# A change to a kernel

A Trainium2 kernel in Tile for eight cores. Each change is traced through the code before it is run; then its result is given, and at the end why.

## The inputs

From the reference program:

~~~python
D_MODEL = 1024
BATCH = 1
SEQ = 512
DEPTH = 1
D_MIX = D_MODEL
POOL_WIDTH = D_MIX // 4
POOL_WINDOWS = (2, 4, 8, 16)
POOL_GROUP = POOL_WIDTH // len(POOL_WINDOWS)
ATT_WIDTH = D_MIX - POOL_WIDTH
HEAD_DIM = 64
N_ATT_HEADS = ATT_WIDTH // HEAD_DIM
DILATED_GROUPS = ((128, 1), (512, 4), (2048, 16))
ATT_BLOCK = 128
N_BUCKETS = 32
MAX_DISTANCE = 2048
N_EXPERTS = 32
TOP_K = 4
D_FF = D_MODEL
SWIGLU_LIMIT = 7.0
SWIGLU_ALPHA = 1.702
MOE_BLOCK = 128
RMS_EPS = 1e-5
NEG_INF = -1e30
kernel_name = 'hybrid_pool_dilated_attn_moe'
_drawn_inputs = setup_float32
def setup_float32(seed: int = 0) -> dict:
    key = jax.random.key(0)
    ks = jax.random.split(key, 16)
    f32 = jnp.float32
    n_in = POOL_WIDTH + 3 * ATT_WIDTH
    nrm = lambda k, shape, scale: jax.random.normal(k, shape, f32) * scale
    return {
        'x': jax.random.normal(ks[0], (BATCH, SEQ, D_MODEL), f32),
        'norm1_g': 1.0 + nrm(ks[1], (DEPTH, D_MODEL), 0.05),
        'w_in': nrm(ks[2], (DEPTH, D_MODEL, n_in), D_MODEL ** -0.5),
        'pool_w': nrm(ks[3], (DEPTH, len(POOL_WINDOWS), POOL_GROUP, POOL_GROUP), POOL_GROUP ** -0.5),
        'pool_scale': 1.0 + nrm(ks[4], (DEPTH, POOL_WIDTH), 0.1),
        'rel_bias': nrm(ks[5], (N_BUCKETS, N_ATT_HEADS), 0.5),
        'w_out': nrm(ks[6], (DEPTH, D_MIX, D_MODEL), D_MIX ** -0.5),
        'norm2_g': 1.0 + nrm(ks[7], (DEPTH, D_MODEL), 0.05),
        'router_w': nrm(ks[8], (DEPTH, D_MODEL, N_EXPERTS), D_MODEL ** -0.5),
        'router_b': nrm(ks[9], (DEPTH, N_EXPERTS), 0.01),
        'w_gate_up': nrm(ks[10], (DEPTH, N_EXPERTS, D_MODEL, 2 * D_FF), D_MODEL ** -0.5),
        'b_gate_up': nrm(ks[11], (DEPTH, N_EXPERTS, 2 * D_FF), 0.02),
        'w_down': nrm(ks[12], (DEPTH, N_EXPERTS, D_FF, D_MODEL), D_FF ** -0.5),
        'b_down': nrm(ks[13], (DEPTH, N_EXPERTS, D_MODEL), 0.02),
        'final_g': 1.0 + nrm(ks[14], (D_MODEL,), 0.05),
    }
def setup_float32(seed=0):
    import zlib
    import numpy as np
    out = dict(_drawn_inputs(seed))
    spreads = {}
    factors = {'b_gate_up': 5.538, 'b_down': 6.299}
    for name, (base, spread) in spreads.items():
        noise = np.random.default_rng([zlib.crc32(name.encode()), seed]).standard_normal(out[name].shape)
        drawn = base * np.exp(spread * noise) if base else spread * noise
        out[name] = __import__('jax').numpy.asarray(drawn.astype(out[name].dtype))
    for name, factor in factors.items():
        out[name] = (out[name] * factor).astype(out[name].dtype)
    return out
def setup_inputs():
    return {k: jnp.asarray(v).astype(jnp.bfloat16) for k, v in setup_float32(0).items()}
~~~

## The kernel

This version passes the check below.

~~~python
import math
from contextlib import ExitStack
import ml_dtypes
import numpy as np
import concourse.bass as bass
import concourse.tile as tile
from concourse import mybir
BF = mybir.dt.bfloat16
F32 = mybir.dt.float32
HF = mybir.dt.float16
ALU = mybir.AluOpType
ACT = mybir.ActivationFunctionType
AX = mybir.AxisListType
G8 = [list(range(8))]
CORES = ("core_a", "core_b", "hbm")
CAP = 96
EPS = 1e-5
NEG = -30000.0
WBUFS = 13
DEPTH = 4
BUCKET_STARTS = [*range(16), 16, 22, 30, 40, 54, 73, 99, 134, 182, 246, 332, 450]
def input_shard_spec():
    return {
        "w_gate_up": (None, CORES, None, None),
        "b_gate_up": (None, CORES, None),
        "w_down": (None, CORES, None, None),
    }
def _bf(a):
    return np.asarray(a, np.float32).astype(ml_dtypes.bfloat16)
def _bias_rows():
    m = np.zeros((34, 640), np.float32)
    for j in range(639):
        delta = 511 - j
        if delta < 0:
            m[32, j] = NEG
            continue
        bucket = max(b for b, s in enumerate(BUCKET_STARTS) if s <= delta)
        m[bucket, j] = 1.0
        mult = (delta <= 128) + (delta % 4 == 0) + (delta % 16 == 0)
        if mult == 0:
            m[32, j] = NEG
        else:
            hi = float(_bf(math.log(mult)))
            m[32, j] = hi
            m[33, j] = math.log(mult) - hi
    return _bf(m)
def _pool_bands():
    out = np.zeros((8, 128, 3, 128), np.float32)
    for c in range(8):
        w = (2, 4, 8, 16)[c // 2]
        for s in range(128):
            for t in range(128):
                if 0 <= t - s < w:
                    out[c, s, 0, t] = 1.0 / min(t + 1, w)
                    out[c, s, 1, t] = 1.0 / w
                if t == s:
                    out[c, s, 0, t] -= 1.0
                    out[c, s, 1, t] -= 1.0
                if t + 128 - s < w:
                    out[c, s, 2, t] = 1.0 / w
    return _bf(out)
def _const_bf():
    eye = np.eye(128, dtype=np.float32)
    tri = np.zeros((128, 128), np.float32)
    one = np.zeros((128, 128), np.float32)
    for k in range(64):
        one[k, :] = 1.0
        for m in range(128):
            tri[k, m] = 1.0 if k < m % 64 else 0.0
    iota = np.broadcast_to(np.arange(1, CAP + 1, dtype=np.float32)[None], (128, CAP))
    return _bf(np.concatenate([eye, tri, one, iota], axis=1))
def kernel(tc, ins, outs):
    with ExitStack() as es:
        _Kernel(tc, ins, outs, es).run()
class _Kernel:
    def __init__(self, tc, ins, outs, es):
        self.tc, self.nc, self.ins, self.out = tc, tc.nc, ins, outs[0]
        self.pool = es.enter_context(tc.sbuf_pool(name="main", bufs=1))
        self.wp = es.enter_context(tc.sbuf_pool(name="wts", bufs=1))
        self.psp = es.enter_context(tc.psum_pool(name="ps", bufs=8))
        self.drp = es.enter_context(tc.tile_pool(name="dr", bufs=1, space=bass.MemoryType.DRAM))
    def T(self, shape, dt, name, **kw):
        return self.pool.tile(shape, dt, name=name, **kw)
    def PS(self, dt=F32):
        return self.psp.tile([128, 512 if dt == F32 else 1024], dt, tag="ps", name="ps")
    def run(self):
        with self.tc.manual_schedule(engines={mybir.EngineType.PE, mybir.EngineType.SP}):
            self.body()
    def exchange(self, dst, src, **pattern):
        tc = self.tc
        with tc.collective(replica_groups=G8, shared_outs=[dst], sems=1) as cc:
            (s0,) = cc.sems
            inc = cc.remote_dma_broadcast_einops(dst, src, remote_sem=s0, **pattern)
            cc.wait_inc(s0, inc, acquire=[dst])
    def weights(self, upto):
        nc, tc, ins = self.nc, self.tc, self.ins
        while self.wslot < min(upto, 24):
            i = self.wslot
            self.wslot += 1
            if i < 16:
                e, k2 = divmod(i, 4)
                t = self.wp.tile([128, 2, 2, 1024], BF, tag="w", bufs=WBUFS, name="gu")
                for kk in range(2):
                    k = 2 * k2 + kk
                    self.gu[e, k] = t[:, kk].rearrange("p a b -> p (a b)")
                    for half in range(2):
                        self.wdma(t[:, kk, half, :], ins["w_gate_up"][0, e, k * 128:(k + 1) * 128, half * 1024:(half + 1) * 1024])
            else:
                q, e2 = divmod(i - 16, 2)
                t = self.wp.tile([128, 2, 8, 256], BF, tag="w", bufs=WBUFS, name="wd")
                for ee in range(2):
                    e = 2 * e2 + ee
                    self.wd[q, e] = t[:, ee]
                    src = ins["w_down"][0, e].rearrange("(f p) c -> p f c", p=128)
                    for fh in range(2):
                        self.wdma(t[:, ee, 4 * fh:4 * fh + 4, :], src[:, 4 * fh:4 * fh + 4, q * 256:(q + 1) * 256])
    def wdma(self, dst, src):
        d = self.nc.sync.dma_start(out=dst, in_=src)
        if len(self.wq) >= DEPTH:
            self.tc.add_manual_dep(d.ins, self.wq[-DEPTH].name, mybir.DependencyInfo(mybir.DependencyClass.Sync, mybir.DependencyReason.DATA), reason="pace")
        self.wq.append(d.ins)
    def body(self):
        tc, nc, ins, out = self.tc, self.nc, self.ins, self.out
        T, PS = self.T, self.PS
        PE, DVE, SC, POOL, SP = nc.tensor, nc.vector, nc.scalar, nc.gpsimd, nc.sync
        self.wslot, self.gu, self.wd, self.wq = 0, {}, {}, []
        SLOW = dict(allow_slow_non_contiguous=True)
        cbf_d = nc.inline_tensor(_const_bf(), name="cbf")
        oh_d = nc.inline_tensor(_bias_rows(), name="onehot")
        band_d = nc.inline_tensor(_pool_bands(), name="bands")
        def ids(eng):
            pid = eng.partition_id()
            grp = eng.snap(pid // 2)
            odd = eng.snap(pid % 2)
            return pid, grp, odd, eng.snap(grp * 3 + odd * 2), eng.snap(grp * 3 + 1)
        wz = T([128, 512], BF, "wz")
        DVE.memset(wz[:], 0.0)
        mhalf = T([128, 1], F32, "mhalf")
        POOL.memset(mhalf[:], -0.5)
        cbf = T([128, 128 * 3 + CAP], BF, "cbf_s")
        SC.dma_start(out=cbf[:], in_=cbf_d[:, :])
        rowsb = T([80, 128], BF, "rowsb")
        SC.dma_start(out=rowsb[0:8, :], in_=ins["norm1_g"][0].rearrange("(k p) -> k p", p=128))
        xall = T([128, 4, 1024], BF, "xall", tag="s2")
        for i in range(4):
            SP.dma_start(out=xall[:, i, :], in_=ins["x"][0, i * 128:(i + 1) * 128, :])
        ident, tri, ones, iota = cbf[:, 0:128], cbf[:, 128:256], cbf[:, 256:384], cbf[:, 384:384 + CAP]
        wraw = T([128, 8, 416], BF, "wraw", tag="s4")
        win = ins["w_in"][0].rearrange("(k p) c -> p k c", p=128)
        pid, grp, odd, hA, hB = ids(SP)
        for o, src, n in ((0, hA * 64 + 256, 64), (64, hB * 64 + 256, 64), (128, hA * 64 + 1024, 64), (192, hB * 64 + 1024, 64),
                          (256, hA * 64 + 1792, 64), (320, hB * 64 + odd * 32 + 1792, 32), (352, grp * 64, 64)):
            SP.dma_start(out=wraw[:, :, o:o + n], in_=win[:, :, bass.ds(src, n)])
        ppid, pgrp, podd, pA, pB = ids(POOL)
        relc = T([32, 2], BF, "relc")
        POOL.dma_start(out=relc[:, 0:1], in_=ins["rel_bias"][:, bass.ds(pA, 1)], **SLOW)
        POOL.dma_start(out=relc[:, 1:2], in_=ins["rel_bias"][:, bass.ds(pB, 1)], **SLOW)
        oh = T([34, 640], BF, "oh")
        POOL.dma_start(out=oh[:], in_=oh_d[:, :])
        identh = T([128, 128], HF, "identh")
        DVE.tensor_copy(identh[:], ident)
        pwarm = PS()
        for _ in range(11):
            PE.matmul(pwarm[:], wz[:, 0:128], wz[:], start=True, stop=True)
        g1c = T([128, 8], F32, "g1c")
        prow = PS(BF)
        PE.transpose(prow[:, 0:8], rowsb[0:8, :], ident[0:8, 0:8])
        DVE.tensor_copy(g1c[:], prow[:, 0:8])
        hT = T([128, 8, 512], HF, "hT", tag="s1")
        for i in range(4):
            junk = T([128, 1024], BF, "junk", bufs=1)
            ss = T([128, 1], F32, "ss", bufs=4)
            SC.activation(junk[:], xall[:, i, :], ACT.Square, accum_out=ss[:])
            ms = T([128, 1], F32, "ms", bufs=4)
            POOL.tensor_scalar(ms[:], ss[:], 1.0 / 1024.0, EPS, op0=ALU.mult, op1=ALU.add)
            rs = T([128, 1], F32, "rs", bufs=4)
            POOL.tensor_tensor(rs[:], ms[:], mhalf[:], op=ALU.pow)
            hn = T([128, 1024], HF, "hn", bufs=2)
            DVE.tensor_scalar(hn[:], xall[:, i, :], rs[:], None, op0=ALU.mult)
            ps = PS(HF)
            for k in range(8):
                PE.transpose(ps[:, k * 128:(k + 1) * 128], hn[:, k * 128:(k + 1) * 128], identh[:])
            pv = ps[:].rearrange("p (k t) -> p k t", k=8)
            DVE.tensor_copy(hT[:, 0:4, i * 128:(i + 1) * 128], pv[:, 0:4, :])
            SC.copy(hT[:, 4:8, i * 128:(i + 1) * 128], pv[:, 4:8, :])
        rows2 = T([72, 128], BF, "rows2")
        band = T([128, 3, 128], BF, "band")
        POOL.dma_start(out=band[:], in_=band_d[bass.ds(ppid, 1)].rearrange("a p b t -> p (a b) t"))
        plw = T([64, 32], BF, "plw")
        POOL.dma_start(out=plw[:], in_=ins["pool_w"][0][bass.ds(pgrp, 1), :, bass.ds(podd * 32, 32)].rearrange("a p d -> p (a d)"), **SLOW)
        pscb = T([128, 1], BF, "pscb")
        DVE.memset(pscb[:], 1.0)
        POOL.dma_start(out=pscb[96:128, :], in_=ins["pool_scale"][0, bass.ds(ppid * 32, 32)].rearrange("(p a) -> p a", a=1), **SLOW)
        psc = T([128, 1], F32, "psc")
        DVE.tensor_copy(psc[:], pscb[:])
        wh = T([128, 8, 416], HF, "wh", tag="s5")
        for o, n in ((0, 256), (256, 160)):
            for k in range(8):
                DVE.tensor_scalar(wh[:, k, o:o + n], wraw[:, k, o:o + n], g1c[:, k:k + 1], None, op0=ALU.mult)
        tab = []
        for h in range(2):
            lw = T([34, 128], BF, f"lw{h}")
            DVE.memset(lw[:], 1.0)
            DVE.tensor_copy(lw[0:32, :], relc[:, h:h + 1].to_broadcast([32, 128]))
            wide = T([128, 640], HF, f"wide{h}")
            for c0, n in ((0, 512), (512, 128)):
                ps = PS()
                PE.matmul(ps[:, :n], lw[:], oh[:, c0:c0 + n], start=True, stop=True)
                SC.copy(wide[:, c0:c0 + n], ps[:, :n])
            dr = self.drp.tile([128, 640], HF, name=f"drt{h}")
            POOL.dma_start(out=dr[:], in_=wide[:])
            tb = T([128, 512], HF, f"tab{h}")
            POOL.dma_start(out=tb[:], in_=bass.AP(tensor=dr[:].tensor, offset=127, ap=[[639, 128], [1, 512]]))
            tab.append(tb)
        wo = T([128, 8, 1024], BF, "wo", tag="s3")
        wod = ins["w_out"][0]
        wo2 = wod[256:1024, :].rearrange("(p h c) n -> h c p n", p=4, h=3, c=64)
        wos = wo[:].rearrange("q (p o) n -> q p o n", o=2)
        SP.dma_start(out=wos[0:64, :, 0, :], in_=wo2[0])
        SP.dma_start(out=wos[0:64, :, 1, :], in_=wo2[2])
        SP.dma_start(out=wos[64:96, :, 0, :], in_=wo2[1, 0:32])
        SP.dma_start(out=wos[64:96, :, 1, :], in_=wo2[1, 32:64])
        SP.dma_start(out=wo[96:128, :, :], in_=wod[0:256, :].rearrange("(r c) n -> c r n", c=32))
        self.weights(WBUFS)
        xo = T([128, 512], BF, "xo")
        g2b = T([128, 512], BF, "g2b")
        gfb = T([128, 512], BF, "gfb")
        for h in range(2):
            hs = slice(64 * h, 64 * h + 64)
            cs = slice(512 * h, 512 * h + 512)
            POOL.dma_start(out=xo[hs, :], in_=ins["x"][0, bass.ds(ppid * 64, 64), cs])
            POOL.dma_start(out=g2b[hs, :], in_=ins["norm2_g"][0, cs].partition_broadcast(64))
        rw = T([128, 8, 32], BF, "rw")
        POOL.dma_start(out=rows2[64:72, :], in_=ins["norm2_g"][0].rearrange("(k p) -> k p", p=128))
        POOL.dma_start(out=rows2[0:64, :], in_=ins["b_gate_up"][0].rearrange("e (f p) -> (e f) p", p=128))
        POOL.dma_start(out=rw[:], in_=ins["router_w"][0].rearrange("(k p) e -> p k e", p=128))
        rb = T([128, 32], BF, "rb")
        POOL.dma_start(out=rb[:], in_=ins["router_b"][0].partition_broadcast(128))
        bdn = T([32, 1024], BF, "bdn")
        POOL.dma_start(out=bdn[:], in_=ins["b_down"][0])
        for h in range(2):
            POOL.dma_start(out=gfb[64 * h:64 * h + 64, :], in_=ins["final_g"][512 * h:512 * h + 512].partition_broadcast(64))
        qs = T([128, 512], BF, "qs")
        ks = T([128, 512], BF, "ks")
        psq, psk = PS(), PS()
        for k in range(8):
            PE.matmul(psq[:], wh[:, k, 0:128], hT[:, k, :], start=k == 0, stop=k == 7)
        SC.activation(qs[:], psq[:], ACT.Copy, scale=0.125)
        for k in range(8):
            PE.matmul(psk[:], wh[:, k, 128:256], hT[:, k, :], start=k == 0, stop=k == 7)
        DVE.tensor_copy(ks[:], psk[:])
        vu = T([128, 4, 160], HF, "vu")
        for ih in range(2):
            ps = PS()
            for ii in range(2):
                i = 2 * ih + ii
                for k in range(8):
                    PE.matmul(ps[:, ii * 160:ii * 160 + 160], hT[:, k, i * 128:(i + 1) * 128], wh[:, k, 256:416], start=k == 0, stop=k == 7)
            (DVE.tensor_copy if ih else SC.copy)(vu[:, 2 * ih:2 * ih + 2, :], ps[:, 0:320].rearrange("p (a b) -> p a b", a=2))
        mix = PS()
        items = [(i, h) for i in range(4) for h in range(2)]
        st = {}
        def scores(n):
            i, h = items[n]
            w = 128 * (i + 1)
            rows = slice(64 * h, 64 * h + 64)
            ps = PS()
            PE.matmul(ps[:, :w], qs[rows, i * 128:(i + 1) * 128], ks[rows, 0:w], start=True, stop=False)
            PE.matmul(ps[:, :w], identh[:], tab[h][:, 384 - 128 * i:512], start=False, stop=True)
            nm = T([128, 1], F32, "nm", bufs=4)
            DVE.tensor_reduce(nm[:], ps[:, :w], AX.X, ALU.max, negate=True)
            pr = T([128, 512], HF, "pr", bufs=4)
            ll = T([128, 1], F32, "ll", bufs=4)
            SC.activation(pr[:, :w], ps[:, :w], ACT.Exp, bias=nm[:], accum_out=ll[:])
            rl = T([128, 1], F32, "rl", bufs=4)
            DVE.reciprocal(rl[:], ll[:])
            DVE.tensor_scalar(pr[:, :w], pr[:, :w], rl[:], None, op0=ALU.mult)
            st[n] = pr
        def transposes(n):
            i, h = items[n]
            w = 128 * (i + 1)
            pr = st[n]
            pt = PS(HF)
            for j in range(i + 1):
                PE.transpose(pt[:, j * 128:(j + 1) * 128], pr[:, j * 128:(j + 1) * 128], identh[:])
            pts = T([128, 512], HF, "pts", bufs=3)
            (DVE.tensor_copy if h else SC.copy)(pts[:, :w], pt[:, :w])
            st[n] = pts
        def values(n):
            i, h = items[n]
            dv = slice(0, 64) if h == 0 else slice(64, 96)
            for j in range(i + 1):
                PE.matmul(mix[dv, i * 128:(i + 1) * 128], vu[:, j, dv], st[n][:, j * 128:(j + 1) * 128], start=j == 0, stop=j == i)
        for n in range(3):
            scores(n)
        psb = PS()
        for i in range(4):
            PE.matmul(psb[0:64, i * 128:(i + 1) * 128], vu[:, i, 96:160], band[:, 0 if i == 0 else 1, :], start=True, stop=i == 0)
            if i:
                PE.matmul(psb[0:64, i * 128:(i + 1) * 128], vu[:, i - 1, 96:160], band[:, 2, :], start=False, stop=True)
        pooled = T([64, 512], HF, "pooled")
        SC.copy(pooled[:], psb[0:64, :])
        for n in range(8):
            transposes(n)
            if n + 3 < 8:
                scores(n + 3)
            if n == 2:
                PE.matmul(mix[96:128, :], plw[:], pooled[:], start=True, stop=True, tile_position=(0, 96))
            if n:
                values(n - 1)
        values(7)
        mine = T([128, 8, 64], HF, "mine")
        mixv = mix[:].rearrange("p (s t) -> p s t", s=8)
        DVE.tensor_scalar(mine[:], mixv, psc[:], None, op0=ALU.mult)
        rec = T([128, 8, 64], HF, "rec")
        self.exchange(rec[:], mine[:], rearrange="R P S F -> S P R F")
        identf = T([128, 128], F32, "identf")
        POOL.tensor_copy(identf[:], ident)
        pair = T([128, 2, 64], F32, "pair")
        POOL.tensor_tensor(pair[:, 0, :], identf[:, 0:64], identf[:, 64:128], op=ALU.add)
        POOL.tensor_scalar(pair[:, 0, :], pair[:, 0, :], 1.0 / 1024.0, None, op0=ALU.mult)
        POOL.tensor_copy(pair[:, 1, :], pair[:, 0, :])
        pairv = pair[:].rearrange("p a b -> p (a b)")
        prow = PS(BF)
        PE.transpose(prow[:, 0:72], rows2[:], ident[0:72, 0:72])
        cols = T([128, 72], F32, "cols")
        SC.copy(cols[:], prow[:, 0:72])
        rwg = T([128, 8, 32], F32, "rwg")
        POOL.tensor_tensor(rwg[:], rw[:], cols[:, 64:72].unsqueeze(2).to_broadcast([128, 8, 32]), op=ALU.mult)
        px = PS()
        for r in range(8):
            for h in range(2):
                PE.matmul(px[64 * h:64 * h + 64, :], rec[:, r, :], wo[:, r, 512 * h:512 * h + 512], start=r == 0, stop=r == 7)
        x2 = T([128, 512], F32, "x2")
        DVE.tensor_tensor(x2[:], px[:], xo[:], op=ALU.add)
        junk2 = T([128, 512], BF, "junk2")
        def rstd_of(cols_, name):
            pp = PS()
            for n_, c_ in enumerate(cols_):
                PE.matmul(pp[:, 0:1], pairv, c_, start=n_ == 0, stop=n_ == len(cols_) - 1)
            s2 = T([128, 1], F32, name + "m")
            DVE.tensor_scalar(s2[:], pp[:, 0:1], EPS, None, op0=ALU.add)
            r_ = T([128, 1], F32, name + "r")
            POOL.tensor_tensor(r_[:], s2[:], mhalf[:], op=ALU.pow)
            return r_
        s1 = T([128, 1], F32, "n2s")
        SC.activation(junk2[:], x2[:], ACT.Square, accum_out=s1[:])
        pxt = PS()
        for c in range(2):
            PE.transpose(pxt[:, c * 128:(c + 1) * 128], x2[:, c * 128:(c + 1) * 128], identf[:])
        rstd2 = rstd_of([s1[:]], "n2")
        h2 = T([128, 512], BF, "h2")
        DVE.scalar_tensor_tensor(h2[:], x2[:], rstd2[:], g2b[:], op0=ALU.mult, op1=ALU.mult)
        every = T([128, 8, 512], BF, "every", tag="s2")
        self.exchange(every[:], h2[:], repeat="R p f -> S p R f")
        for c in range(2, 4):
            PE.transpose(pxt[:, c * 128:(c + 1) * 128], x2[:, c * 128:(c + 1) * 128], identf[:])
        x2t = T([128, 512], F32, "x2t", tag="hn", bufs=2)
        SC.copy(x2t[:], pxt[:])
        plg = PS()
        for kk in range(8):
            h, c = kk // 4, kk % 4
            for dup in range(2):
                PE.matmul(plg[64 * dup:64 * dup + 64, 0:32], x2t[:, c * 128 + 64 * h:c * 128 + 64 * h + 64], rwg[:, kk, :], start=kk == 0, stop=kk == 7)
        lg = T([128, 32], F32, "lg")
        DVE.scalar_tensor_tensor(lg[:], plg[:, 0:32], rstd2[:], rb[:], op0=ALU.mult, op1=ALU.add)
        v8 = T([128, 8], F32, "v8")
        DVE.max(v8[:], lg[:])
        nv = T([128, 1], F32, "nv")
        DVE.tensor_scalar(nv[:], v8[:, 0:1], -1.0, None, op0=ALU.mult)
        ex = T([128, 32], F32, "ex")
        SC.activation(ex[:], lg[:], ACT.Exp, bias=nv[:])
        em = T([128, 32], F32, "em")
        es_ = T([128, 1], F32, "es_")
        DVE.scalar_tensor_tensor(em[:], lg[:], v8[:, 3:4], ex[:], op0=ALU.is_ge, op1=ALU.mult, accum_out=es_[:])
        er = T([128, 1], F32, "er")
        DVE.reciprocal(er[:], es_[:])
        gates = T([128, 8, 4], BF, "gates")
        DVE.tensor_scalar(gates[:], em[:].rearrange("p (s e) -> p s e", s=8), er[:], None, op0=ALU.mult)
        gall = T([128, 8, 4], BF, "gall")
        self.exchange(gall[:], gates[:], rearrange="R P S F -> S P R F")
        msk = T([128, 8, 4], BF, "msk")
        DVE.tensor_scalar(msk[:], gall[:], 0.0, None, op0=ALU.is_gt)
        ppos = PS()
        PE.matmul(ppos[:, 0:32], tri[0:64, :], msk[0:64].rearrange("p r e -> p (r e)"), start=True, stop=False)
        for r in range(7):
            PE.matmul(ppos[:, 4 * (r + 1):32], ones[0:64, :], msk[0:64, r:r + 1, :].to_broadcast([64, 7 - r, 4]), start=False, stop=r == 6)
        posm = T([128, 8, 4], F32, "posm")
        DVE.scalar_tensor_tensor(posm[:].rearrange("p r e -> p (r e)"), ppos[:, 0:32], 1.0, msk[:].rearrange("p r e -> p (r e)"), op0=ALU.add, op1=ALU.mult)
        P = T([128, 8, 4, CAP], BF, "P", tag="s4")
        for r in range(8):
            for e in range(4):
                DVE.tensor_scalar(P[:, r, e, :], iota, posm[:, r, e:e + 1], None, op0=ALU.is_equal)
        XT = T([128, 8, 4 * CAP], BF, "XT", tag="s1")
        pg = [PS() for _ in range(8)]
        for r in range(8):
            for c in range(4):
                for h in range(2):
                    hs = slice(64 * h, 64 * h + 64)
                    PE.matmul(pg[4 * h + c][:, 0:4 * CAP], every[hs, r, c * 128:(c + 1) * 128], P[hs, r].rearrange("p e s -> p (e s)"), start=r == 0, stop=r == 7)
        for k in (0, 4, 1, 5, 2, 6, 3, 7):
            (DVE.tensor_copy if k < 4 else SC.copy)(XT[:, k, :], pg[k][:, 0:4 * CAP])
        act = []
        gat = T([128, 4, 512], BF, "gat", tag="s5")
        gsl = T([128, 4], F32, "gsl")
        x2b = T([128, 512], F32, "x2b", tag="junk")
        for e in range(4):
            gs = T([128, 8, CAP], BF, "gs", bufs=1)
            us = T([128, 8, CAP], BF, "us", bufs=1)
            for fh in range(2):
                pgt_, pup_ = PS(), PS()
                for ff in range(4):
                    f = fh * 4 + ff
                    o = slice(ff * CAP, (ff + 1) * CAP)
                    for k in range(8):
                        PE.matmul(pgt_[:, o], self.gu[e, k][:, f * 128:(f + 1) * 128], XT[:, k, e * CAP:(e + 1) * CAP], start=k == 0, stop=k == 7)
                    DVE.tensor_scalar(gs[:, f, :], pgt_[:, o], cols[:, e * 16 + f:e * 16 + f + 1], 7.0, op0=ALU.add, op1=ALU.min)
                    for k in range(8):
                        PE.matmul(pup_[:, o], self.gu[e, k][:, 1024 + f * 128:1024 + (f + 1) * 128], XT[:, k, e * CAP:(e + 1) * CAP], start=k == 0, stop=k == 7)
                    SC.activation(us[:, f, :], pup_[:, o], ACT.Identity, bias=cols[:, e * 16 + 8 + f:e * 16 + 9 + f])
            self.weights(WBUFS + 4 * (e + 1))
            sg = T([128, 8, CAP], BF, "sg", bufs=1)
            SC.activation(sg[:], gs[:], ACT.Sigmoid, scale=1.702)
            DVE.tensor_tensor(sg[:], sg[:], gs[:], op=ALU.mult)
            DVE.tensor_scalar(us[:], us[:], 7.0, -7.0, op0=ALU.min, op1=ALU.max)
            a = T([128, 8, CAP], BF, f"act{e}")
            DVE.scalar_tensor_tensor(a[:], us[:], 1.0, sg[:], op0=ALU.add, op1=ALU.mult)
            act.append(a)
            if e == 0:
                for ee in range(4):
                    pt = PS(BF)
                    for r in range(8):
                        PE.transpose(pt[0:CAP, r * 64:(r + 1) * 64], P[0:64, r, ee, :], ident[0:64, 0:64])
                    (DVE.tensor_copy if ee % 2 else SC.copy)(gat[0:CAP, ee, :], pt[0:CAP, 0:512])
                psl = PS()
                for ee in range(4):
                    for r in range(8):
                        PE.matmul(psl[0:CAP, ee:ee + 1], P[0:64, r, ee, :], gall[0:64, r, ee:ee + 1], start=r == 0, stop=r == 7)
                DVE.tensor_copy(gsl[0:CAP, :], psl[0:CAP, 0:4])
                pgt = PS(BF)
                PE.transpose(pgt[0:32, 0:128], gates[:].rearrange("p s e -> p (s e)"), ident)
                gtt = T([32, 128], BF, "gtt")
                SC.copy(gtt[:], pgt[0:32, 0:128])
                pbd = PS()
                for h in range(2):
                    PE.matmul(pbd[64 * h:64 * h + 64, :], gtt[:, 0:64], bdn[:, 512 * h:512 * h + 512], start=True, stop=True)
                DVE.tensor_tensor(x2b[:], pbd[:], x2[:], op=ALU.add)
        self.weights(24)
        x3 = T([128, 512], F32, "x3", tag="hn", bufs=2)
        s3 = T([128, 2], F32, "n3s")
        px3 = None
        rs = T([128, 8, 8, 2, 64], BF, "rs", tag="s3")
        snd = [rs[:, q] for q in range(4)]
        rcv = [rs[:, 4 + q] for q in range(4)]
        def reduce(q):
            h, a = divmod(q, 2)
            hs = slice(64 * h, 64 * h + 64)
            cs = slice(256 * a, 256 * a + 256)
            for kk in range(2):
                for r in range(8):
                    PE.matmul(px3[hs, 256 * a + 128 * kk:256 * a + 128 * kk + 128], rcv[q][:, r, kk, :], ident, start=r == 0, stop=r == 7)
            DVE.tensor_tensor(x3[hs, cs], px3[hs, cs], x2b[hs, cs], op=ALU.add)
            SC.activation(junk2[hs, cs], x3[hs, cs], ACT.Square, accum_out=s3[hs, a:a + 1])
        pend = None
        for q in range(4):
            po = [PS(), PS()]
            def combine(q_, e_, yg_, po_):
                for kk in range(2):
                    PE.matmul(po_[kk][:], yg_[0:CAP, kk * 128:(kk + 1) * 128], gat[0:CAP, e_, :], start=e_ == 0, stop=e_ == 3)
                if e_ == 3:
                    DVE.tensor_copy(snd[q_][:, :, 0, :], po_[0][:].rearrange("p (s t) -> p s t", s=8))
                    SC.copy(snd[q_][:, :, 1, :], po_[1][:].rearrange("p (s t) -> p s t", s=8))
                    self.exchange(rcv[q_], snd[q_], rearrange="R P S a b -> S P R a b")
            for e in range(4):
                py = PS()
                for f in range(8):
                    PE.matmul(py[0:CAP, 0:256], act[e][:, f, :], self.wd[q, e][:, f, :], start=f == 0, stop=f == 7)
                yg = T([128, 256], BF, "yg", bufs=3)
                if e % 2:
                    DVE.tensor_scalar(yg[0:CAP, :], py[0:CAP, 0:256], gsl[0:CAP, e:e + 1], None, op0=ALU.mult)
                else:
                    SC.activation(yg[0:CAP, :], py[0:CAP, 0:256], ACT.Copy, scale=gsl[0:CAP, e:e + 1])
                if pend:
                    combine(*pend)
                pend = (q, e, yg, po)
            if q == 1:
                px3 = PS()
            if q >= 1:
                reduce(q - 1)
        combine(*pend)
        reduce(3)
        rstd3 = rstd_of([s3[:, 0:1], s3[:, 1:2]], "n3")
        y = T([128, 512], BF, "y")
        DVE.scalar_tensor_tensor(y[:], x3[:], rstd3[:], gfb[:], op0=ALU.mult, op1=ALU.mult)
        fin = T([128, 8, 512], BF, "fin", tag="s2")
        self.exchange(fin[:], y[:], repeat="R p f -> S p R f")
        for h in range(2):
            (SP if h else SC).dma_start(
                out=out[0].rearrange("(r t) (h c) -> h t r c", r=8, h=2)[h],
                in_=fin[64 * h:64 * h + 64, :, :])
~~~

## The check

Each version is built for the chip and then run in the instruction-level simulator with its race detector on. The run must end, and the outputs must be finite and agree with the reference within bounds. A version can fail by a data race, a semaphore race, a deadlock, NaN or inf, wrong values, a read of memory that it has not written, or a refusal by the build. The simulator fills memory that was never written with NaN and refuses most reads of bytes that still belong to an earlier tile. Tile gives a tile its slot at its first write; tiles of one tag take their slots in the order in which the code first writes them, while other ready work may be reordered; a deadlock over slots is found when the kernel is built.

## Change 1, to the kernel above

~~~diff
--- before.py
+++ after.py
@@ -68,7 +68,7 @@
         for m in range(128):
             tri[k, m] = 1.0 if k < m % 64 else 0.0
     iota = np.broadcast_to(np.arange(1, CAP + 1, dtype=np.float32)[None], (128, CAP))
-    return _bf(np.concatenate([eye, tri, one, iota], axis=1))
+    return _bf(np.concatenate([eye, eye[::-1], tri, one, iota], axis=1))
 def kernel(tc, ins, outs):
     with ExitStack() as es:
         _Kernel(tc, ins, outs, es).run()
@@ -84,7 +84,7 @@
     def PS(self, dt=F32):
         return self.psp.tile([128, 512 if dt == F32 else 1024], dt, tag="ps", name="ps")
     def run(self):
-        with self.tc.manual_schedule(engines={mybir.EngineType.PE, mybir.EngineType.SP}):
+        with self.tc.manual_schedule(engines={mybir.EngineType.PE, mybir.EngineType.SP, mybir.EngineType.Pool}):
             self.body()
     def exchange(self, dst, src, **pattern):
         tc = self.tc
@@ -137,52 +137,78 @@
         DVE.memset(wz[:], 0.0)
         mhalf = T([128, 1], F32, "mhalf")
         POOL.memset(mhalf[:], -0.5)
-        cbf = T([128, 128 * 3 + CAP], BF, "cbf_s")
+        onesf = T([128, 128], F32, "onesf")
+        POOL.memset(onesf[:], 1.0)
+        lw = T([34, 2], BF, "lw")
+        DVE.memset(lw[:], 1.0)
+        cbf = T([128, 128 * 4 + CAP], BF, "cbf_s")
         SC.dma_start(out=cbf[:], in_=cbf_d[:, :])
-        rowsb = T([80, 128], BF, "rowsb")
+        rowsb = T([8, 128], BF, "rowsb")
         SC.dma_start(out=rowsb[0:8, :], in_=ins["norm1_g"][0].rearrange("(k p) -> k p", p=128))
         xall = T([128, 4, 1024], BF, "xall", tag="s2")
         for i in range(4):
             SP.dma_start(out=xall[:, i, :], in_=ins["x"][0, i * 128:(i + 1) * 128, :])
-        ident, tri, ones, iota = cbf[:, 0:128], cbf[:, 128:256], cbf[:, 256:384], cbf[:, 384:384 + CAP]
+        ident, flip, tri, ones = (cbf[:, 128 * n:128 * n + 128] for n in range(4))
+        iota = cbf[:, 512:512 + CAP]
         wraw = T([128, 8, 416], BF, "wraw", tag="s4")
         win = ins["w_in"][0].rearrange("(k p) c -> p k c", p=128)
         pid, grp, odd, hA, hB = ids(SP)
-        for o, src, n in ((0, hA * 64 + 256, 64), (64, hB * 64 + 256, 64), (128, hA * 64 + 1024, 64), (192, hB * 64 + 1024, 64),
-                          (256, hA * 64 + 1792, 64), (320, hB * 64 + odd * 32 + 1792, 32), (352, grp * 64, 64)):
+        for o, src, n in ((0, hA * 64 + 256, 64), (64, hB * 64 + 256, 64), (128, hA * 64 + 1024, 64), (192, hB * 64 + 1024, 64)):
             SP.dma_start(out=wraw[:, :, o:o + n], in_=win[:, :, bass.ds(src, n)])
         ppid, pgrp, podd, pA, pB = ids(POOL)
-        relc = T([32, 2], BF, "relc")
-        POOL.dma_start(out=relc[:, 0:1], in_=ins["rel_bias"][:, bass.ds(pA, 1)], **SLOW)
-        POOL.dma_start(out=relc[:, 1:2], in_=ins["rel_bias"][:, bass.ds(pB, 1)], **SLOW)
+        POOL.dma_start(out=lw[0:32, 0:1], in_=ins["rel_bias"][:, bass.ds(pA, 1)], **SLOW)
+        POOL.dma_start(out=lw[0:32, 1:2], in_=ins["rel_bias"][:, bass.ds(pB, 1)], **SLOW)
         oh = T([34, 640], BF, "oh")
         POOL.dma_start(out=oh[:], in_=oh_d[:, :])
         identh = T([128, 128], HF, "identh")
         DVE.tensor_copy(identh[:], ident)
-        pwarm = PS()
-        for _ in range(11):
-            PE.matmul(pwarm[:], wz[:, 0:128], wz[:], start=True, stop=True)
+        identf = T([128, 128], F32, "identf")
+        DVE.tensor_copy(identf[:], ident)
+        def fill(n, cols=512):
+            pf = PS()
+            for _ in range(n):
+                PE.matmul(pf[:, :cols], wz[:, 0:128], wz[:, :cols], start=True, stop=True)
+        fill(6)
         g1c = T([128, 8], F32, "g1c")
         prow = PS(BF)
-        PE.transpose(prow[:, 0:8], rowsb[0:8, :], ident[0:8, 0:8])
-        DVE.tensor_copy(g1c[:], prow[:, 0:8])
+        pxT = [PS(BF) for _ in range(4)]
+        ss = T([128, 4], F32, "ss")
+        ms = T([128, 4], F32, "ms")
+        rs = T([128, 4], F32, "rs1")
+        diag = T([128, 4, 128], F32, "diag")
+        bline = self.drp.tile([2, 640], HF, name="bline")
+        line = T([2, 640], HF, "line")
+        for i in range(4):
+            for k in range(8):
+                PE.transpose(pxT[k // 2][:, (k % 2) * 512 + i * 128:(k % 2) * 512 + i * 128 + 128], xall[:, i, k * 128:(k + 1) * 128], ident)
+            if i == 0:
+                PE.transpose(prow[:, 0:8], rowsb[0:8, :], ident[0:8, 0:8])
+                DVE.tensor_copy(g1c[:], prow[:, 0:8])
+            junk = T([128, 1024], BF, "junk", bufs=2)
+            if i == 2:
+                DVE.scalar_tensor_tensor(junk[:], xall[:, i, :], 1.0, xall[:, i, :], op0=ALU.mult, op1=ALU.mult, accum_out=ss[:, i:i + 1])
+            else:
+                SC.activation(junk[:], xall[:, i, :], ACT.Square, accum_out=ss[:, i:i + 1])
+            POOL.tensor_scalar(ms[:, i:i + 1], ss[:, i:i + 1], 1.0 / 1024.0, EPS, op0=ALU.mult, op1=ALU.add)
+            POOL.tensor_tensor(rs[:, i:i + 1], ms[:, i:i + 1], mhalf[:], op=ALU.pow)
+            POOL.tensor_scalar(diag[:, i, :], identf[:], rs[:, i:i + 1], None, op0=ALU.mult)
+        for c0, n in ((0, 512), (512, 128)):
+            ps = PS()
+            PE.matmul(ps[0:2, :n], lw[:], oh[:, c0:c0 + n], start=True, stop=True)
+            DVE.tensor_copy(line[:, c0:c0 + n], ps[0:2, :n])
+        SP.dma_start(out=bline[:], in_=line[:])
+        for o, src, n in ((256, hA * 64 + 1792, 64), (320, hB * 64 + odd * 32 + 1792, 32), (352, grp * 64, 64)):
+            SP.dma_start(out=wraw[:, :, o:o + n], in_=win[:, :, bass.ds(src, n)])
+        self.weights(1)
+        tab = T([128, 2, 512], HF, "tab")
+        SP.dma_start(out=tab[:], in_=bass.AP(tensor=bline[:].tensor, offset=0, ap=[[1, 128], [640, 2], [1, 512]]))
         hT = T([128, 8, 512], HF, "hT", tag="s1")
-        for i in range(4):
-            junk = T([128, 1024], BF, "junk", bufs=1)
-            ss = T([128, 1], F32, "ss", bufs=4)
-            SC.activation(junk[:], xall[:, i, :], ACT.Square, accum_out=ss[:])
-            ms = T([128, 1], F32, "ms", bufs=4)
-            POOL.tensor_scalar(ms[:], ss[:], 1.0 / 1024.0, EPS, op0=ALU.mult, op1=ALU.add)
-            rs = T([128, 1], F32, "rs", bufs=4)
-            POOL.tensor_tensor(rs[:], ms[:], mhalf[:], op=ALU.pow)
-            hn = T([128, 1024], HF, "hn", bufs=2)
-            DVE.tensor_scalar(hn[:], xall[:, i, :], rs[:], None, op0=ALU.mult)
-            ps = PS(HF)
-            for k in range(8):
-                PE.transpose(ps[:, k * 128:(k + 1) * 128], hn[:, k * 128:(k + 1) * 128], identh[:])
-            pv = ps[:].rearrange("p (k t) -> p k t", k=8)
-            DVE.tensor_copy(hT[:, 0:4, i * 128:(i + 1) * 128], pv[:, 0:4, :])
-            SC.copy(hT[:, 4:8, i * 128:(i + 1) * 128], pv[:, 4:8, :])
+        for k in range(8):
+            pv = pxT[k // 2][:, (k % 2) * 512:(k % 2) * 512 + 512]
+            if k in (2, 5, 7):
+                SC.activation(hT[:, k, :], pv, ACT.Copy, scale=g1c[:, k:k + 1])
+            else:
+                DVE.tensor_scalar(hT[:, k, :], pv, g1c[:, k:k + 1], None, op0=ALU.mult)
         rows2 = T([72, 128], BF, "rows2")
         band = T([128, 3, 128], BF, "band")
         POOL.dma_start(out=band[:], in_=band_d[bass.ds(ppid, 1)].rearrange("a p b t -> p (a b) t"))
@@ -193,25 +219,6 @@
         POOL.dma_start(out=pscb[96:128, :], in_=ins["pool_scale"][0, bass.ds(ppid * 32, 32)].rearrange("(p a) -> p a", a=1), **SLOW)
         psc = T([128, 1], F32, "psc")
         DVE.tensor_copy(psc[:], pscb[:])
-        wh = T([128, 8, 416], HF, "wh", tag="s5")
-        for o, n in ((0, 256), (256, 160)):
-            for k in range(8):
-                DVE.tensor_scalar(wh[:, k, o:o + n], wraw[:, k, o:o + n], g1c[:, k:k + 1], None, op0=ALU.mult)
-        tab = []
-        for h in range(2):
-            lw = T([34, 128], BF, f"lw{h}")
-            DVE.memset(lw[:], 1.0)
-            DVE.tensor_copy(lw[0:32, :], relc[:, h:h + 1].to_broadcast([32, 128]))
-            wide = T([128, 640], HF, f"wide{h}")
-            for c0, n in ((0, 512), (512, 128)):
-                ps = PS()
-                PE.matmul(ps[:, :n], lw[:], oh[:, c0:c0 + n], start=True, stop=True)
-                SC.copy(wide[:, c0:c0 + n], ps[:, :n])
-            dr = self.drp.tile([128, 640], HF, name=f"drt{h}")
-            POOL.dma_start(out=dr[:], in_=wide[:])
-            tb = T([128, 512], HF, f"tab{h}")
-            POOL.dma_start(out=tb[:], in_=bass.AP(tensor=dr[:].tensor, offset=127, ap=[[639, 128], [1, 512]]))
-            tab.append(tb)
         wo = T([128, 8, 1024], BF, "wo", tag="s3")
         wod = ins["w_out"][0]
         wo2 = wod[256:1024, :].rearrange("(p h c) n -> h c p n", p=4, h=3, c=64)
@@ -240,23 +247,35 @@
         POOL.dma_start(out=bdn[:], in_=ins["b_down"][0])
         for h in range(2):
             POOL.dma_start(out=gfb[64 * h:64 * h + 64, :], in_=ins["final_g"][512 * h:512 * h + 512].partition_broadcast(64))
+        rec = T([128, 8, 64], HF, "rec")
+        every = T([128, 8, 512], BF, "every")
+        gall = T([128, 8, 4], BF, "gall")
+        block = ExitStack()
+        cc = block.enter_context(tc.collective(replica_groups=G8, shared_outs=[rec[:], every[:], gall[:]], sems=3))
         qs = T([128, 512], BF, "qs")
         ks = T([128, 512], BF, "ks")
-        psq, psk = PS(), PS()
+        psq, psk, prs = PS(), PS(), PS()
         for k in range(8):
-            PE.matmul(psq[:], wh[:, k, 0:128], hT[:, k, :], start=k == 0, stop=k == 7)
-        SC.activation(qs[:], psq[:], ACT.Copy, scale=0.125)
+            PE.matmul(psq[:], wraw[:, k, 0:128], hT[:, k, :], start=k == 0, stop=k == 7)
+        for i in range(4):
+            PE.matmul(prs[:, i * 128:(i + 1) * 128], onesf[:], diag[:, i, :], start=True, stop=True)
+        rsb = T([128, 512], F32, "rsb", tag="hn", bufs=2)
+        SC.copy(rsb[:], prs[:])
         for k in range(8):
-            PE.matmul(psk[:], wh[:, k, 128:256], hT[:, k, :], start=k == 0, stop=k == 7)
-        DVE.tensor_copy(ks[:], psk[:])
+            PE.matmul(psk[:], wraw[:, k, 128:256], hT[:, k, :], start=k == 0, stop=k == 7)
+        DVE.scalar_tensor_tensor(qs[:], psq[:], 0.125, rsb[:], op0=ALU.mult, op1=ALU.mult)
+        DVE.tensor_tensor(ks[:], psk[:], rsb[:], op=ALU.mult)
         vu = T([128, 4, 160], HF, "vu")
         for ih in range(2):
             ps = PS()
             for ii in range(2):
                 i = 2 * ih + ii
                 for k in range(8):
-                    PE.matmul(ps[:, ii * 160:ii * 160 + 160], hT[:, k, i * 128:(i + 1) * 128], wh[:, k, 256:416], start=k == 0, stop=k == 7)
-            (DVE.tensor_copy if ih else SC.copy)(vu[:, 2 * ih:2 * ih + 2, :], ps[:, 0:320].rearrange("p (a b) -> p a b", a=2))
+                    PE.matmul(ps[:, ii * 160:ii * 160 + 160], hT[:, k, i * 128:(i + 1) * 128], wraw[:, k, 256:416], start=k == 0, stop=k == 7)
+                if ih:
+                    DVE.tensor_scalar(vu[:, i, :], ps[:, ii * 160:ii * 160 + 160], rs[:, i:i + 1], None, op0=ALU.mult)
+                else:
+                    SC.activation(vu[:, i, :], ps[:, ii * 160:ii * 160 + 160], ACT.Copy, scale=rs[:, i:i + 1])
         mix = PS()
         items = [(i, h) for i in range(4) for h in range(2)]
         st = {}
@@ -266,7 +285,7 @@
             rows = slice(64 * h, 64 * h + 64)
             ps = PS()
             PE.matmul(ps[:, :w], qs[rows, i * 128:(i + 1) * 128], ks[rows, 0:w], start=True, stop=False)
-            PE.matmul(ps[:, :w], identh[:], tab[h][:, 384 - 128 * i:512], start=False, stop=True)
+            PE.matmul(ps[:, :w], flip, tab[:, h, 384 - 128 * i:512], start=False, stop=True)
             nm = T([128, 1], F32, "nm", bufs=4)
             DVE.tensor_reduce(nm[:], ps[:, :w], AX.X, ALU.max, negate=True)
             pr = T([128, 512], HF, "pr", bufs=4)
@@ -312,10 +331,8 @@
         mine = T([128, 8, 64], HF, "mine")
         mixv = mix[:].rearrange("p (s t) -> p s t", s=8)
         DVE.tensor_scalar(mine[:], mixv, psc[:], None, op0=ALU.mult)
-        rec = T([128, 8, 64], HF, "rec")
-        self.exchange(rec[:], mine[:], rearrange="R P S F -> S P R F")
-        identf = T([128, 128], F32, "identf")
-        POOL.tensor_copy(identf[:], ident)
+        send0 = cc.remote_dma_broadcast_einops(rec[:], mine[:], remote_sem=cc.sems[0], rearrange="R P S F -> S P R F")
+        cc.wait_inc(cc.sems[0], send0, acquire=[rec[:]])
         pair = T([128, 2, 64], F32, "pair")
         POOL.tensor_tensor(pair[:, 0, :], identf[:, 0:64], identf[:, 64:128], op=ALU.add)
         POOL.tensor_scalar(pair[:, 0, :], pair[:, 0, :], 1.0 / 1024.0, None, op0=ALU.mult)
@@ -351,8 +368,7 @@
         rstd2 = rstd_of([s1[:]], "n2")
         h2 = T([128, 512], BF, "h2")
         DVE.scalar_tensor_tensor(h2[:], x2[:], rstd2[:], g2b[:], op0=ALU.mult, op1=ALU.mult)
-        every = T([128, 8, 512], BF, "every", tag="s2")
-        self.exchange(every[:], h2[:], repeat="R p f -> S p R f")
+        send1 = cc.remote_dma_broadcast_einops(every[:], h2[:], remote_sem=cc.sems[1], repeat="R p f -> S p R f")
         for c in range(2, 4):
             PE.transpose(pxt[:, c * 128:(c + 1) * 128], x2[:, c * 128:(c + 1) * 128], identf[:])
         x2t = T([128, 512], F32, "x2t", tag="hn", bufs=2)
@@ -377,8 +393,10 @@
         DVE.reciprocal(er[:], es_[:])
         gates = T([128, 8, 4], BF, "gates")
         DVE.tensor_scalar(gates[:], em[:].rearrange("p (s e) -> p s e", s=8), er[:], None, op0=ALU.mult)
-        gall = T([128, 8, 4], BF, "gall")
-        self.exchange(gall[:], gates[:], rearrange="R P S F -> S P R F")
+        send2 = cc.remote_dma_broadcast_einops(gall[:], gates[:], remote_sem=cc.sems[2], rearrange="R P S F -> S P R F")
+        cc.wait_inc(cc.sems[1], send1, acquire=[every[:]])
+        cc.wait_inc(cc.sems[2], send2, acquire=[gall[:]])
+        block.close()
         msk = T([128, 8, 4], BF, "msk")
         DVE.tensor_scalar(msk[:], gall[:], 0.0, None, op0=ALU.is_gt)
         ppos = PS()
@@ -403,7 +421,7 @@
         act = []
         gat = T([128, 4, 512], BF, "gat", tag="s5")
         gsl = T([128, 4], F32, "gsl")
-        x2b = T([128, 512], F32, "x2b", tag="junk")
+        x2b = T([128, 512], F32, "x2b", tag="junk", bufs=2)
         for e in range(4):
             gs = T([128, 8, CAP], BF, "gs", bufs=1)
             us = T([128, 8, CAP], BF, "us", bufs=1)
~~~

### Trace

1. The hunks in order.
 - `_const_bf` gains `eye[::-1]`; `cbf` grows to 608 columns.
 - `manual_schedule` adds Pool.
 - Setup: new `onesf`, `lw` [34,2], early `identf` and `fill`. The `wraw` loads are split in two.
 - Norm 1: raw `xall` is transposed into four `pxT` banks. `ss/ms/rs` become [128,4] and `diag` is new. `junk` takes two buffers.
 - Bias: `line`, DRAM `bline` and one `tab` replace `wide`, `drt` and two `tab`s. `wh` goes, leaving tag s5 to `gat`.
 - `hT` takes the `g1c` scale on evacuation.
 - `rec`, `every` and `gall` move into one three-semaphore collective, and `every` leaves tag s2.
 - QKV reads `wraw`; `prs`/`rsb` apply the row scale.
 - Scores use `flip`.
 - Sends and waits are spread out; `x2b` says `bufs=2`.

2. Constants. The concatenation is eye, flip, tri, one, iota: 4*128+96 = 608. The generator gives n = 0..3 in that order and iota is `cbf[:, 512:608]`. The slices agree.

3. Does the flipped table give the old bias? The old read at 127+639p+j is row p, column 127-p+j. The new `ap=[[1,128],[640,2],[1,512]]` gives `tab[p,h,j] = line[h,p+j]`. `flip[k,m]` is 1 at k = 127-m, so output row m is `line[h,127-m+j]`. For i=0 the slice is 384:512, for i=3 it is 0:512. The largest flat index is 127+640+511 = 1278 of 1280, and zero column 639 is never read for h=0. Values are equal.

4. Who fills `lw`? `DVE.memset(lw[:], 1.0)` covers 34x2, then two Pool DMAs replace rows 0..31; rows 32 and 33 stay 1.0. The matmul writes `ps[0:2, :n]`, n = 512 then 128, and both pieces reach `line` before `bline`. The `tab` load follows on SP; Tile tracks the DRAM tile and supplies the completion wait, as the hand-built read of `dr` had. The skill's DMA page says one queue alone would not order these two transfers, so the order rests on that wait.

5. Norm algebra. `hT[:,k,t]` is x times g1, without rstd. In `prs`, `onesf` against `diag[:, i, :]` sums over partitions, so every row holds `rs` of token 128i+m. `rsb` therefore scales columns of q and k, and `vu` is scaled per token partition by `rs[:, i:i+1]`. The 0.125 stays in the q expression. The ss column for i=2 comes from DVE with `accum_out`, the rest from ACT. Each new DVE op has at most one PSUM input. `rs` is rebound to the s3 tile only after these reads. Numbers are sound.

6. PSUM slots. First writes run: `pf` (1), `pxT` 0..3 (5), `prow` (6), two bias `ps` (8). `psq`, `psk` and `prs` take the places of `pf`, `prow` and a bias bank. The two `vu` tiles need later frees, which the evacuations provide without waiting on PE work behind them. Is a bank shared by `hT` readers a collision? k=2 (ACT) and k=3 (DVE) share `pxT[1]`; Tile serialises two engines on one tensor's bank. The same rule makes PE's second `vu` column group wait for the evacuation of columns 0:160. Transposes of bf16 overwrite aligned pairs over 128 columns, so nothing accumulates there.

7. Pool in program order. Its stream is the `lw` and `oh` DMAs, the `ss` work, the loads, then the later arithmetic. If sends and waits also follow program order, `send1` needs `h2`, which needs `rstd2` pow, earlier in the stream; `send2` needs `gates`, also upstream. Both waits follow `send2`. No instruction waits on something placed behind it. On SP, `bline` waits for `line`, which needs `oh` on Pool and nothing later on SP.

8. The collective. Each buffer has its own semaphore, so no wait can be met by another transfer's increment. `rec` is acquired before `px`; `every` and `gall` before `block.close()` and their readers. None of the three buffers shares a tag, so no remote write can hit a live older tile. `fin` is next in s2 after `xall`, whose readers ended in norm 1.

9. Does SBUF still hold it? Every tag in `main` holds its own slots, and `wts` holds 13 x 8192 = 106496 bytes per partition. Adding the old version, tiles padded to 32 bytes:
 - s1..s5: 8192+8192+16384+6656+6656 = 46080, total 152576.
 - `hn` 4096, `junk` 2048, `pr` 4096, `pts` 3072, `act` 6144, `gs/us/sg` 4608, `yg` 1536: 25600, total 178176.
 - `wz` 1024, `cbf` 960, `rowsb` 256, `oh` 1280, `identh` 256, `rows2` 256, `band` 768, `plw` 64, `lw` 512, `wide` 2560, `tab` 2048: 9984, total 188160.
 - `xo/g2b/gfb` 3072, `rw` 512, `rb` 64, `bdn` 2048, `qs/ks` 2048, `vu` 1280, `pooled` 1024, `mine` 1024, `rec` 1024: 12096, total 200256.
 - `identf` 512, `pair` 512, `cols` 288, `rwg` 1024, `x2` 2048, `junk2` 1024, `h2` 1024, `y` 1024, `gtt` 256: 7712, total 207968.
 - Small ones: `nm/ll/rl` 384, `ss/ms/rs` 384, `lg/ex/em/posm` 512, `gates/gall/msk` 192, sixteen of 32 bytes 512: 1984, total 209952.

10. The limit. The Trainium skill's SBUF page gives 224 KiB per partition less 16 KiB of descriptor scratch, 212992 bytes. The old kernel fits with about 3,000 to spare, less than one more weight slot.

11. The growth in bytes: `every` +8192, `junk` +2048, `diag` +2048, `line` +1280, `onesf` +512, `cbf` +256. Freed: `wide` -2560, s5 6656 to 4096 -2560, `lw0/lw1` -512, the small statistics 384 to 96 -288. `relc` becomes the small `lw`, and `tab`, `identf` and `rowsb` keep their size. The net is +8416, so the total is 218368, which is 5376 over 212992. Could a tag merge absorb it? `every` has no tag argument beyond its name, and `WBUFS` stays 13.

12. Weighing. The arithmetic, ordering and semaphores trace through. The one fault found is space: moving `every` out of s2 costs a full 8 KiB where about 3 KiB was free. It would be met in allocation, before any instruction runs, on every schedule. The doubt is whether the builder reserves the whole 16 KiB scratch. The expectation is a refusal for lack of SBUF space.

Verdict before the run: the build refuses it (chance of passing: 38 in 100).

### Result

The version was refused by the build.

~~~text
ValueError: Not enough space for pool "wts" with 104 kb per partition, max_allocated=0 in MemoryType.SB. There was 98.59375 kb per partition left
Pool allocated at kernel.py:96
~~~

## Trying a fix

Steps 9 to 12 found it. Pool "wts" needs 104 kb, the 106496 bytes of `WBUFS` = 13; 98.59375 kb is 100960, so 5536 are missing, against the trace's 5376. The repair must free that: `every`, moved out of s2, costs 8192, and `xall` is dead there.

~~~diff
--- before.py
+++ after.py
@@ -249,5 +249,5 @@
             POOL.dma_start(out=gfb[64 * h:64 * h + 64, :], in_=ins["final_g"][512 * h:512 * h + 512].partition_broadcast(64))
         rec = T([128, 8, 64], HF, "rec")
-        every = T([128, 8, 512], BF, "every")
+        every = T([128, 8, 512], BF, "every", tag="s2")
         gall = T([128, 8, 4], BF, "gall")
         block = ExitStack()
~~~

The shared slot returns 8192 bytes per partition, leaving 2656 after the 5536 missing ones. Order in s2 is `xall`, `every`, `fin`, as in the kernel before the change. The new risk is that the long collective opens on a reused slot, but every reader of `xall` stands before it and needs nothing behind it. The three-semaphore collective stays whole. A second fault hidden by the refusal is the larger doubt. Chance of passing: 79 in 100.

The patched version passed the check.

The pass confirms that one shared slot gives back enough space and that the three-semaphore collective, first reached here, also passes; the patched version was not run on a chip. The patch cures the fault for the check. It gives up only the separate slot of `every`, which again waits for the readers of `xall` and precedes `fin`. Lowering `WBUFS` to 12 would free 8192 bytes as well, untested, at the cost of one weight slot.

## Why change 1 failed

The rule is Tile's: tiles of one tag share that tag's slots, and a tile with no `tag` goes under its own name. Before the change, `tag="s2"` let `xall`, `every` and `fin` use one slot in turn. The other changes nearly cancel: +6144 against -5920 bytes, a net +224.

On a chip. The build refuses this version, so no program exists and nothing reaches a chip.

The trace in hindsight. Steps 9 to 12 decided it, and they hold on the fault. The listed tiles add up as stated, and 160 bytes of the shortfall remain unexplained by them. The result settles step 12's doubt: about the whole 16 KiB scratch is indeed reserved. Step 7 rested on a guess, "If sends and waits also follow program order"; `cc.wait_inc` only declares a count and by default executes nothing, so its deadlock question does not arise from those waits. The refusal came at build, so nothing in steps 3 to 8 ran in the failing version; the patched version shares that code, with `every` in s2, and passed.

To carry over. When a change moves a tile's allocation, compare its `tag` before and after: a dropped tag costs new bytes when the tiles left in the shared slot keep it at its size, as `xall` and `fin` do here. Add the pool totals against the space left for the later pool, here 13 weight slots.
